# A change to a kernel

A Trainium2 kernel in raw Bass. Each change is traced through the code before it is run; then its result is given, and at the end why.

## The inputs

From the reference program:

~~~python
D_MODEL = 1024
BATCH = 1
SEQ = 512
DEPTH = 4
N_MIXERS = 3
N_NSA = (DEPTH + 2) // 3
N_SGU = (DEPTH + 1) // 3
N_POOL = DEPTH // 3
RMS_EPS = 1e-6
LN_EPS = 1e-5
NEG_INF = -1e30
FORCE_SCORE = 1e9
NSA_HEADS = 16
NSA_KV_GROUPS = 4
NSA_HPG = NSA_HEADS // NSA_KV_GROUPS
NSA_HEAD_DIM = D_MODEL // NSA_HEADS
CMP_BLOCK = 32
CMP_STRIDE = 16
CMP_HIDDEN = 4 * NSA_HEAD_DIM
SEL_BLOCK = 64
SEL_TOPN = 16
WINDOW = 512
NSA_QBLOCK = 64
NSA_IN = NSA_HEADS * NSA_HEAD_DIM + 6 * NSA_KV_GROUPS * NSA_HEAD_DIM + 3 * NSA_HEADS
ROPE_THETA = 500000.0
ROPE_DIM = NSA_HEAD_DIM // 4
SGU_GROUPS = 8
SGU_WIDTH = D_MODEL
SGU_GROUP_DIM = SGU_WIDTH // SGU_GROUPS
SGU_CHUNK = 128
POOL_WINDOWS = (2, 4, 8, 16)
POOL_GROUPS = len(POOL_WINDOWS)
POOL_WIDTH = D_MODEL
POOL_GROUP_DIM = POOL_WIDTH // POOL_GROUPS
FFN_HIDDEN = -(-8 * D_MODEL // (3 * 256)) * 256
kernel_name = 'hybrid_nsa_gmlp_pool_swiglu_trunk'
~~~

The reference program's inputs, by name, type and shape:

~~~text
x: float32 [1, 512, 1024]
positions: int32 [1, 512]
mix_norm: float32 [4, 1024]
ffn_norm: float32 [4, 1024]
final_norm: float32 [1024]
nsa_w_in: float32 [2, 1024, 2608]
nsa_cmp_pos_k: float32 [2, 32, 64]
nsa_cmp_k_w1: float32 [2, 2048, 256]
nsa_cmp_k_w2: float32 [2, 256, 64]
nsa_cmp_pos_v: float32 [2, 32, 64]
nsa_cmp_v_w1: float32 [2, 2048, 256]
nsa_cmp_v_w2: float32 [2, 256, 64]
nsa_w_out: float32 [2, 1024, 1024]
sgu_w_in: float32 [1, 1024, 2048]
sgu_ln_g: float32 [1, 1024]
sgu_ln_b: float32 [1, 1024]
sgu_w_s: float32 [1, 8, 128, 128]
sgu_b_s: float32 [1, 8, 128]
sgu_w_out: float32 [1, 1024, 1024]
pool_w_in: float32 [1, 1024, 1024]
pool_w_grp: float32 [1, 4, 256, 256]
pool_scale: float32 [1, 1024]
pool_w_out: float32 [1, 1024, 1024]
ffn_w_gate_up: float32 [4, 1024, 5632]
ffn_w_down: float32 [4, 2816, 1024]
~~~

## The kernel

This version passes the check below. Parts that the changes do not touch are left out, as marked.

~~~python
from contextlib import ExitStack
import numpy as np
import concourse.bass as bass
from concourse import mybir
F32 = mybir.dt.float32
F32R = mybir.dt.float32r
BF16 = mybir.dt.bfloat16
I32 = mybir.dt.int32
ALU = mybir.AluOpType
ACT = mybir.ActivationFunctionType
AX = mybir.AxisListType
P = 128
S = 512
D = 1024
MT = D // P
TT = S // P
HEADS, GROUPS, DH = 16, 4, 64
NCMP = 32
HIDDEN_TILES = 22
PARTS = (8, 8, 6)
BW = 1024
RING = 4
# ... lines 23 to 29 stand in the diff
MIXERS = (("nsa", 0), ("sgu", 0), ("pool", 0), ("nsa", 1))
MIX_BLOCKS = {"nsa": 38, "sgu": 25, "pool": 18}
FFN_BLOCKS = 2 * HIDDEN_TILES + MT * len(PARTS)
(KC, VC, KS, KWIN, W1K, W1V, W2, Q, GATE, V, NSA_OUT) = (0, 2, 4, 6, 8, 12, 16, 17, 25, 26, 30)
# ... lines 34 to 39 left out
PAR = {}
_at = 0
for _name, _n in (("gn", 9 * MT), ("ln_g", MT), ("ln_b", MT), ("pool_scale", MT), ("pos", 2 * 2 * 16),
                  ("invf", 1), ("anyvalid", 1), ("corr", 4 * POOL_PAD)):
# ... lines 44 to 51 stand in the diff
        self.mix, self.ffn, self.nsa = [], [], []
# ... lines 53 to 66 left out
    def part_block(self, l, p):
        up = self.ffn[l] + sum(2 * n + MT for n in PARTS[:p])
# ... lines 69 to 74 stand in the diff
    with ctx:
        def sb(name, shape, dt):
            return ctx.enter_context(nc.sbuf_tensor(name, shape, dt))
# ... lines 78 to 84 stand in the diff
        w_lo = sb("w_lo", [P, RING, BW], F32R)
        hid_hi = sb("hid_hi", [P, MT, S], F32R)
        hid_lo = sb("hid_lo", [P, MT, S], F32R)
        mix_hi = sb("mix_hi", [P, MT, S], F32R)
        mix_lo = sb("mix_lo", [P, MT, S], F32R)
        big = sb("big", [P, 2 * GROUPS * KCW], F32)
        tmp = sb("tmp", [P, 4, S], F32)
        rstat = sb("rstat", [P, S + 2 * TT], F32)
        vstat = sb("vstat", [P, S + 2 * TT], F32)
        work = sb("work", [P, 2, S], F32)
        work2 = sb("work2", [P, 2, S], F32)
        rope = sb("rope", [P, 2, S], F32)
        sm_hi = sb("sm_hi", [P, GROUPS, 4 * DH], F32R)
        sm_lo = sb("sm_lo", [P, GROUPS, 4 * DH], F32R)
        par = sb("par", [P, PAR_COLS], F32)
        ident = sb("ident", [P, P], F32)
        tril = sb("tril", [P, P], BF16)
        ones = sb("ones", [P, P], F32R)
# ... lines 103 to 109 stand in the diff
        vc_hi = sb("vc_hi", [P, DH], F32R)
# ... lines 111 to 128 stand in the diff
        cm_lo = mix_lo[:, :, :].rearrange("p (v k) t -> p v (k t)", v=2)
        kc2 = big[:, :].rearrange("p (v g t) -> p v g t", v=2, g=GROUPS)
        qf = big[:, 0:MT * S].rearrange("p (m t) -> p m t", m=MT)
# ... lines 132 to 139 left out
        bias_t = work[:, :, :].rearrange("p a b -> p (a b)")
        bs_t = work2[:, :, :].rearrange("p a b -> p (a b)")
# ... lines 142 to 147 stand in the diff
        def tile(t, m):
            return t[:, m, :] if type(m) is int else t[:, bass.ds(m, 1), :].rearrange("p o t -> p (o t)")
        def g_of(n, m):
            return par[:, bass.ds(PAR["gn"] + n * MT + m, 1)]
# ... lines 152 to 158 left out
        block_done = sem("block_done")
        taken = sem("taken")
        xs_hi_ready, xs_lo_ready = sem("xs_hi_ready"), sem("xs_lo_ready")
# ... lines 162 to 167 left out
        con_ready, ones_ready, rope_step, rope_sin = (sem(n) for n in (
            "con_ready", "ones_ready", "rope_step", "rope_sin"))
        tab_ready = sem("tab_ready")
        rq_hi_ready, rq_lo_ready, swapped, rot_b, rotated = (sem(n) for n in (
            "rq_hi_ready", "rq_lo_ready", "swapped", "rot_b", "rotated"))
        kc_rows, key_hi_ready, key_lo_ready = sem("kc_rows"), sem("key_hi_ready"), sem("key_lo_ready")
        kc_pad = sem("kc_pad")
# ... lines 175 to 189 stand in the diff
            sem(n) for n in ("ws_masked", "bias_ready", "u_gelu", "mixed", "sv_ready", "mix_full",
                             "mix_hi_ready", "mix_lo_ready"))
        pool_step, d_full, d_hi, d_lo, y_hi, y_lo, z_pad = (sem(n) for n in (
            "pool_step", "d_full", "d_hi", "d_lo", "y_hi", "y_lo", "z_pad"))
        y_out = sem("y_out")
        norm_of_mixer = lambda l: 2 * l
        norm_of_ffn = lambda l: 2 * l + 1
        def wait_past(eng, sem_, value):
            if not (type(value) is int and value <= 0):
                eng.wait_ge(sem_, value)
# ... lines 200 to 224 left out
        def _(gp):
            def squares(n):
# ... lines 227 to 230 left out
                gp.tensor_tensor(work[:, 0, :], x[:, 0, :], x[:, 0, :], ALU.mult).then_inc(sq_step, 1)
                with gp.Fori(1, MT) as m:
                    wait_x(gp, n, m)
                    gp.wait_ge(sq_step, 2 * m + base - 1)
                    gp.tensor_tensor(work2[:, 0, :], tile(x, m), tile(x, m), ALU.mult).then_inc(sq_step, 1)
# ... lines 236 to 256 stand in the diff
                    group(g)
# ... lines 258 to 266 left out
        def _(act):
            def split(b, slot=None):
# ... lines 269 to 271 left out
                act.wait_ge(raw_full[k], 16 * (nth + 1) if nth is not None else (b - k) * 8 + 16)
                if not (type(b) is int and b < RING):
                    act.wait_ge(block_done, b - RING + 1)
                nc.scalar.activation(w_hi[:, slot, :], raw[:, k, :], ACT.Copy).then_inc(w_hi_ready, 1)
            def split_after(b, slot):
# ... lines 277 to 283 stand in the diff
            def root(n):
                act.wait_ge(var_ready, 2 * (n + 1))
                nc.scalar.activation(rstat[:, :], vstat[:, :], ACT.Sqrt).then_inc(std_ready, 1)
# ... lines 287 to 334 left out
            def nsa(l, a):
# ... lines 336 to 404 left out
                act.wait_ge(block_done, b + 1)
                for t in range(TT):
# ... lines 407 to 469 stand in the diff
                    group(g)
# ... lines 471 to 521 left out
            nc.scalar.activation(tril[:, :], con[:, CON["tril"]:CON["tril"] + P], ACT.Copy).then_inc(con_ready, 1)
            nc.scalar.activation(swap[:, :], con[:, CON["swap"]:CON["swap"] + P], ACT.Copy).then_inc(con_ready, 1)
            nc.scalar.activation(ident_b[:, :], con[:, CON["ident"]:CON["ident"] + P], ACT.Copy
                                 ).then_inc(con_ready, 1)
            nc.scalar.activation(causal_b[:, :], con[:, CON["causal"]:CON["causal"] + P], ACT.Copy
# ... lines 527 to 533 stand in the diff
            for b in range(AHEAD):
                split(b)
            act.wait_ge(rope_step, ROPE_STEPS)
            nc.scalar.activation(rope[:, 1, :], tmp[:, 1, :], ACT.Sin).then_inc(rope_sin, 1)
            nc.scalar.activation(rope[:, 0, :], tmp[:, 2, :], ACT.Sin).then_inc(rope_sin, 1)
# ... lines 539 to 551 left out
        def _(dve):
# ... lines 553 to 558 left out
                split(b + AHEAD, (slot + AHEAD) % RING)
# ... lines 560 to 566 stand in the diff
                nc.vector.tensor_tensor(sq_lo, work[:, 0, :], f32(sq_hi), ALU.subtract).then_inc(sq_lo_ready, 1)
            def rsqrt_steps(v, y, t, sem_, base):
                nc.vector.reciprocal(y, y).then_inc(sem_, 1)
# ... lines 570 to 646 left out
            def nsa(l, a):
# ... lines 648 to 758 left out
                b, slot = B + GATE, (B + GATE) % RING
                split_after(b, slot)
# ... lines 761 to 860 stand in the diff
                for half in range(2):
# ... lines 862 to 993 left out
            angle_step(10, nc.vector.tensor_scalar(turn, ang, float(np.pi / 2), None, ALU.add))
            angle_step(11, nc.vector.tensor_scalar(aux, turn, float(np.pi), -2.0 * float(np.pi), ALU.is_gt,
# ... lines 996 to 1002 stand in the diff
                if kind == "nsa":
# ... lines 1004 to 1017 left out
        def _(pe):
            def mm(out_, w, v, start, stop):
                return nc.tensor.matmul(out_, w, v, start=start, stop=stop)
            def mm3(out_, w, v, start, stop):
                mm(out_, w[0], v[0], start, False)
                mm(out_, w[0], v[1], False, False)
                return mm(out_, w[1], v[0], False, stop)
# ... lines 1025 to 1030 left out
            def project(b, slot, nk, mov, ready=None):
                open_block(b)
                for k in range(nk):
                    if ready is not None:
# ... lines 1035 to 1041 stand in the diff
                pe.wait_ge(sq_lo_ready, n + 1)
                if n == 0:
# ... lines 1044 to 1046 left out
                for t in range(TT):
                    mm(bank[5][:, 2 * t:2 * t + 2], sq_hi[:, bass.ts(t, P)], ones[:, 0:2], True, False)
                    last = mm(bank[5][:, 2 * t:2 * t + 2], sq_lo[:, bass.ts(t, P)], ones[:, 0:2], False, True)
# ... lines 1050 to 1083 left out
            def values(b0, banks, free, width=S):
                pe.wait_ge(taken, free)
                for j in range(4):
                    pe.wait_ge(w_lo_ready, b0 + j + 1)
# ... lines 1088 to 1094 stand in the diff
                B = plan.mix[l]
# ... lines 1096 to 1130 left out
                b, slot = B + GATE, (B + GATE) % RING
# ... lines 1132 to 1138 stand in the diff
                attention(l, a)
# ... lines 1140 to 1162 stand in the diff
                            mm(dst[:, bass.ts(j, NCMP)], q, kc_hi[:, bass.ds(g * NCMP, NCMP)], False, False)
                            last = mm(dst[:, bass.ts(j, NCMP)], q, kc_lo[:, bass.ds(g * NCMP, NCMP)], False, j == 3)
                    else:
                        br, j = (r - 1) // 4, (r - 1) % 4
                        q = q_st[:, j, bass.ts(t, P)]
                        width = P * (t + 1)
# ... lines 1169 to 1171 left out
                        mm(dst[:, 0:width], q, keys[1], False, False)
# ... lines 1173 to 1229 stand in the diff
                for k in range(MT):
# ... lines 1231 to 1255 left out
            def pool(l):
# ... lines 1257 to 1262 left out
                for i in range(2):
# ... lines 1264 to 1268 left out
                    for q in range(4):
# ... lines 1270 to 1274 left out
                        for c in range(2):
                            k = 2 * (2 * i + q // 2) + c
                            pe.wait_ge(d_lo, k + 1)
                            last = mm3(bank[q][:, :], wslot(slot, (2 * q + c) * P), hid(k), c == 0, c == 1)
                    last.then_inc(block_done, 1)
# ... lines 1280 to 1286 stand in the diff
                    nsa(l, a)
# ... lines 1288 to 1332 left out
        both = np.stack([gate, lin], axis=1)
# ... lines 1334 to 1343 left out
    def put(name, v, at=0):
# ... lines 1345 to 1358 left out
    half = ROPE_DIM // 2
# ... lines 1360 to 1367 left out
def _consts():
    con = np.zeros((P, CON_COLS), np.float32)
    r = np.arange(P)
    con[:, CON["ident"]:CON["ident"] + P] = np.eye(P)
    half = ROPE_DIM // 2
# ... lines 1373 to 1378 left out
    n = np.arange(P) % NCMP
# ... lines 1380 to 1386 stand in the diff
    from concourse.bass_utils import run_bass_kernel_spmd
    i = {k: np.asarray(v) for k, v in inputs.items()}
    plan = Plan(mixers)
# ... lines 1390 to 1405 left out
~~~

## The check

Each version is built for the chip and then run in the instruction-level simulator with its race detector on. The run must end, and the outputs must be finite and agree with the reference within bounds. A version can fail by a data race, a semaphore race, a deadlock, NaN or inf, wrong values, a read of memory that it has not written, or a refusal by the build. The simulator fills memory that was never written with NaN and refuses most reads of bytes that still belong to an earlier tile.

## Change 1, to the kernel above

~~~diff
--- before.py
+++ after.py
@@ -23,7 +23,6 @@
 RAW = 2
 AHEAD = RING - 1
 KCW = S + 16
-VW = DH + 2
 POOL_PAD = 16
 RMS_EPS, LN_EPS, NEG = 1e-6, 1e-5, -1e30
 ROPE_THETA, ROPE_DIM = 500000.0, 16
@@ -44,8 +43,8 @@
     PAR[_name] = _at
     _at += _n
 PAR_COLS = _at
-CON = {"ident": 0, "swap": 128, "causal": 256, "tril": 384, "cmask": 512, "blk": 512 + TT * P}
-CON_COLS = CON["blk"] + 4
+CON = {"ident": 0, "swap": 128, "causal": 256, "tril": 384, "cmask": 512, "end": 512 + TT * P}
+CON_COLS = CON["end"]
 class Plan:
     def __init__(self, mixers):
         self.mixers = mixers
@@ -69,6 +68,18 @@
         return up, up + 2 * PARTS[p]
     def norm_blocks(self, n):
         return self.out_block(n // 2) if n % 2 else self.part_block(n // 2 - 1, 2)[1]
+UNITS, PACKS = 9 * TT, 5 * TT
+def pack_end(s):
+    if not 0 <= s < UNITS:
+        return None
+    t, r = s // 9, s % 9
+    return 5 * t + r // 2 if r % 2 == 0 else None
+def pack_splits(c):
+    w = P if c % 5 == 0 else 2 * P * (c // 5 + 1)
+    return [(i, min(S, w - S * i)) for i in range(-(-w // S))]
+def splits_before(c):
+    return sum(len(pack_splits(i)) for i in range(c))
+SPLITS = splits_before(PACKS)
 def build(nc, x_in, positions, stream, params, consts, b_s, out, mixers=MIXERS):
     plan = Plan(mixers)
     ctx = ExitStack()
@@ -78,7 +89,7 @@
         def sem(name):
             return ctx.enter_context(nc.semaphore(name))
         x = sb("x", [P, MT, S], F32)
-        xs_hi = sb("xs_hi", [P, MT * S + 64], F32R)
+        xs_hi = sb("xs_hi", [P, MT, S], F32R)
         xs_lo = sb("xs_lo", [P, MT, S], F32R)
         raw = sb("raw", [P, RAW, BW], F32)
         w_hi = sb("w_hi", [P, RING, BW], F32R)
@@ -103,7 +114,6 @@
         swap = sb("swap", [P, P], F32R)
         ident_b = sb("ident_b", [P, P], BF16)
         causal_b = sb("causal_b", [P, P], BF16)
-        blk = sb("blk", [P, 4], F32R)
         cmask_b = sb("cmask_b", [P, TT, P], BF16)
         kc_hi = sb("kc_hi", [P, P], F32R)
         kc_lo = sb("kc_lo", [P, P], F32R)
@@ -111,18 +121,25 @@
         vc_lo = sb("vc_lo", [P, DH], F32R)
         gates = sb("gates", [P, TT, 3, HEADS], F32)
         nmax = sb("nmax", [P, 4, 4], F32)
-        den = sb("den", [P, 3, 4], F32)
-        wgt = sb("wgt", [P, 3, 4], F32)
+        den = sb("den", [P, 4], F32)
+        cden = sb("cden", [P, 2, 4], F32)
         bnst = sb("bnst", [P, TT, 2, 6], F32)
         mv = sb("mv", [P, TT, 2], F32)
         lstd = sb("lstd", [P, 4, TT], F32)
         bank = [ctx.enter_context(nc.psum_tensor(f"bank{i}", [P, S], F32)) for i in range(8)]
-        xh = xs_hi[:, 0:MT * S].rearrange("p (m t) -> p m t", m=MT)
-        val_hi = xs_hi[:, 0:TT * 8 * VW].rearrange("p (t n c) -> p t n c", t=TT, n=8)
-        val_lo = xs_hi[:, TT * 8 * VW:TT * 8 * (VW + DH)].rearrange("p (t n c) -> p t n c", t=TT, n=8)
-        q_st = xs_lo[:, 0:4, :]
-        pt_hi = xs_lo[:, 4:6, :]
-        pt_lo = xs_lo[:, 6:8, :]
+        q_st = xs_hi[:, 0:4, :]
+        q_by_half = q_st.rearrange("p (jj h) t -> p h jj t", h=2)
+        vs_hi = xs_hi[:, 4:6, :].rearrange("p a (k c) -> p (a k) c", k=2).rearrange(
+            "p t (b h d) -> p t b h d", b=2, h=2)
+        vs_lo = xs_hi[:, 6:8, :].rearrange("p a (k c) -> p (a k) c", k=2).rearrange(
+            "p t (b h d) -> p t b h d", b=2, h=2)
+        pt_hi = xs_lo[:, 0:4, :]
+        pt_lo = xs_lo[:, 4:8, :]
+        val = tmp
+        prob = [w[:, k, :] for w in (work, work2) for k in range(2)]
+        vcr_hi = sm_hi[:, 2:3, :].rearrange("p o (g d) -> p (o g) d", g=GROUPS)
+        vcr_lo = sm_lo[:, 2:3, :].rearrange("p o (g d) -> p (o g) d", g=GROUPS)
+        vcs_hi, vcs_lo = sm_hi[:, 3, 0:P], sm_lo[:, 3, 0:P]
         key_hi = hid_hi[:, :, :].rearrange("p (r g) t -> p r g t", r=2)
         key_lo = hid_lo[:, :, :].rearrange("p (r g) t -> p r g t", r=2)
         cm_hi = mix_hi[:, :, :].rearrange("p (v k) t -> p v (k t)", v=2)
@@ -142,6 +159,7 @@
         v_hi = hid_hi[:, :, :].rearrange("p m t -> p (m t)").rearrange("p (t c) -> p t c", t=TT)
         v_lo = hid_lo[:, :, :].rearrange("p m t -> p (m t)").rearrange("p (t c) -> p t c", t=TT)
         con = big[:, 0:CON_COLS]
+        diag = vstat[:, 0:4 * P].rearrange("p (k n) -> p k n", k=4)
         rrow, rcol = rstat[:, 0:S], rstat[:, S:S + 2 * TT].rearrange("p (t c) -> p t c", c=2)
         def f32(ap):
             return ap.bitcast(F32)
@@ -175,15 +193,16 @@
         cm_full, cm_hi_ready, cm_lo_ready = sem("cm_full"), sem("cm_hi_ready"), sem("cm_lo_ready")
         ch_full, ch_hi_ready = sem("ch_full"), sem("ch_hi_ready")
         kcmp_hi, vcmp_full, vcmp_hi, vcmp_lo = (sem(n) for n in ("kcmp_hi", "vcmp_full", "vcmp_hi", "vcmp_lo"))
-        vcb_zero, vcb_hi, vcb_lo, val_ones, val_hi_ready = (sem(n) for n in (
-            "vcb_zero", "vcb_hi", "vcb_lo", "val_ones", "val_hi_ready"))
+        vcr_ready = sem("vcr_ready")
         gate_ready = sem("gate_ready")
         q_hi_ready, q_lo_ready = sem("q_hi_ready"), sem("q_lo_ready")
-        score_ready, max_ready, prob_ready, prob_t, pt_hi_ready, pt_lo_ready, pv_done = (sem(n) for n in (
-            "score_ready", "max_ready", "prob_ready", "prob_t", "pt_hi_ready", "pt_lo_ready", "pv_done"))
-        cmax_ready = sem("cmax_ready")
-        o_step, den_step, o_sum, o_full, ot_ready, ot_hi_ready, ot_lo_ready = (sem(n) for n in (
-            "o_step", "den_step", "o_sum", "o_full", "ot_ready", "ot_hi_ready", "ot_lo_ready"))
+        score_ready, max_ready, cmax_ready, prob_ready, csum_ready, recip_ready = (sem(n) for n in (
+            "score_ready", "max_ready", "cmax_ready", "prob_ready", "csum_ready", "recip_ready"))
+        cwgt_ready, diag_ready = sem("cwgt_ready"), sem("diag_ready")
+        prob_t, pt_hi_ready, pt_lo_ready, pv_done = (sem(n) for n in (
+            "prob_t", "pt_hi_ready", "pt_lo_ready", "pv_done"))
+        vs_hi_ready, vs_lo_ready, vcs_hi_ready, vcs_lo_ready, o_hi_ready, o_lo_ready = (sem(n) for n in (
+            "vs_hi_ready", "vs_lo_ready", "vcs_hi_ready", "vcs_lo_ready", "o_hi_ready", "o_lo_ready"))
         v_gelu, ln_step, ln_var, ln_std, vn_ready, vn_hi, vn_lo = (sem(n) for n in (
             "v_gelu", "ln_step", "ln_var", "ln_std", "vn_ready", "vn_hi", "vn_lo"))
         ws_masked, bias_ready, u_gelu, mixed, sv_ready, mix_full, mix_hi_ready, mix_lo_ready = (
@@ -236,21 +255,31 @@
                     gp.wait_ge(sq_step, 2 * m + base)
                     gp.tensor_tensor(work[:, 0, :], work[:, 0, :], work2[:, 0, :], ALU.add).then_inc(sq_step, 1)
             def nsa(l, a):
-                gp.wait_ge(block_done, plan.mix[l] + GATE)
-                gp.wait_ge(swapped, 14 * (a + 1))
-                gp.memset(sm_hi[:, :, :].bitcast(F32), 0.0).then_inc(vcb_zero, 1)
-                gp.memset(sm_lo[:, :, :].bitcast(F32), 0.0).then_inc(vcb_zero, 1)
+                gp.wait_ge(vcmp_lo, a + 1)
+                for g in range(GROUPS):
+                    for j in range(4):
+                        for dst, src in ((vcr_hi, vc_hi), (vcr_lo, vc_lo)):
+                            nc.gpsimd.tensor_copy(dst[32 * j:32 * j + 32, g, :], f32(src[32 * g:32 * g + 32, :])
+                                                  ).then_inc(vcr_ready, 1)
                 def group(g):
-                    for t in range(TT):
-                        e = g * TT + (16 * a + t)
-                        gp.wait_ge(o_step, 3 * e + 2)
-                        gp.tensor_tensor(tmp[:, 3, 0:256], work[:, 0, 0:256], work[:, 0, 256:512], ALU.add
-                                         ).then_inc(o_sum, 1)
-                        gp.wait_ge(o_sum, e + 1)
-                        gp.wait_ge(o_step, 3 * e + 3)
-                        wait_past(gp, ot_ready, e)
-                        gp.tensor_tensor(work2[:, 0, 0:256], tmp[:, 3, 0:256], work[:, 1, 0:256], ALU.add
-                                         ).then_inc(o_full, 1)
+                    for s in range(UNITS):
+                        t, r = s // 9, s % 9
+                        u = g * UNITS + (TT * UNITS * a + s)
+                        if r == 0:
+                            e = g * TT + (16 * a + t)
+                            gp.wait_ge(recip_ready, u + 1)
+                            nc.gpsimd.tensor_tensor(cden[:, 1, :], gates[:, t, 0, bass.ds(g * 4, 4)], cden[:, 0, :],
+                                                    ALU.mult).then_inc(cwgt_ready, 1)
+                            gp.wait_ge(cwgt_ready, e + 1)
+                            pc = prob[s % 4][:, 0:P].rearrange("p (j n) -> p j n", j=4)
+                            nc.gpsimd.tensor_tensor(pc, pc, cden[:, 1, :].unsqueeze(2).broadcast_to([P, 4, NCMP]),
+                                                    ALU.mult).then_inc(diag_ready, 1)
+                        else:
+                            gp.wait_ge(recip_ready, u + 1)
+                            head = bass.ds(g * 4 + (r - 1) % 4, 1)
+                            nc.gpsimd.tensor_scalar(diag[:, s % 4, :], ident[:, :],
+                                                    gates[:, t, 1 + (r - 1) // 4, head], den[:, s % 4:s % 4 + 1],
+                                                    ALU.mult, ALU.mult).then_inc(diag_ready, 1)
                 if a == 0:
                     group(0)
                 with gp.Fori(1 if a == 0 else 0, GROUPS) as g:
@@ -277,7 +306,7 @@
                 split(b + AHEAD, (slot + AHEAD) % RING)
             def xs_high(n, m):
                 wait_x(act, n, m)
-                nc.scalar.activation(tile(xh, m), tile(x, m), ACT.Copy, scale=g_of(n, m)).then_inc(xs_hi_ready, 1)
+                nc.scalar.activation(tile(xs_hi, m), tile(x, m), ACT.Copy, scale=g_of(n, m)).then_inc(xs_hi_ready, 1)
             def sum_split(n):
                 act.wait_ge(sq_step, (2 * MT - 1) * (n + 1))
                 nc.scalar.activation(sq_hi, work[:, 0, :], ACT.Copy).then_inc(sq_hi_ready, 1)
@@ -407,63 +436,60 @@
                     nc.scalar.activation(gates[:, t, :, :].rearrange("p a b -> p (a b)"),
                                          bank[slot][:, 48 * t:48 * t + 48], ACT.Sigmoid,
                                          scale=rcol[:, t, 0:1]).then_inc(gate_ready, 1)
-                act.wait_ge(vcb_zero, 2 * (a + 1))
-                act.wait_ge(vcmp_hi, a + 1)
-                for g in range(GROUPS):
-                    for j in range(4):
-                        nc.scalar.activation(sm_hi[32 * j:32 * j + 32, g, DH * j:DH * j + DH],
-                                             f32(vc_hi[32 * g:32 * g + 32, :]), ACT.Copy).then_inc(vcb_hi, 1)
                 for j in range(4):
                     split_after(B + V + j, (B + V + j) % RING)
                 act.wait_ge(block_done, B + V + 4)
-                for t in range(TT):
-                    nc.scalar.activation(val_hi[:, t, :, 0:DH],
-                                         bank[(B + V + t) % RING][:, :].rearrange("p (n c) -> p n c", c=DH),
-                                         ACT.Copy, scale=rcol[:, t, 0:1]).then_inc(val_hi_ready, 1)
-                attention(a)
+                attention(l, a)
                 out_projection(l)
-            def attention(a):
+            def attention(l, a):
+                def stage_high(g, t):
+                    for h in range(2):
+                        nc.scalar.activation(q_by_half[64 * h:64 * h + 64, h, :, bass.ts(t, P)],
+                                             qf[64 * h:64 * h + 64, bass.ds(g * 2, 2), bass.ts(t, P)],
+                                             ACT.Copy, scale=DH ** -0.5).then_inc(q_hi_ready, 1)
+                    act.wait_ge(taken, plan.mix[l] + V + t + 1)
+                    for br in range(2):
+                        v = val[:, t, bass.ds((g + 4 * br) * DH, DH)].unsqueeze(1).broadcast_to([P, 2, DH])
+                        nc.scalar.activation(vs_hi[:, t, br, :, :], v, ACT.Copy).then_inc(vs_hi_ready, 1)
                 def group(g):
-                    u0 = g * 36
-                    for j in range(4):
-                        h = 64 * (j % 2)
-                        wait_past(act, pv_done, u0 + 144 * a)
-                        nc.scalar.activation(q_st[h:h + 64, j:j + 1, :], qf[h:h + 64, bass.ds(g * 2 + j // 2, 1), :],
-                                             ACT.Copy, scale=DH ** -0.5).then_inc(q_hi_ready, 1)
-                    for s in range(36 + 8):
-                        if 0 <= s - 2 < 36:
-                            k = s - 2
-                            u = u0 + (144 * a + k)
-                            width = P if k % 9 == 0 else P * (k // 9 + 1)
-                            act.wait_ge(prob_t, u + 1)
-                            if not (a == 0 and k < 2):
-                                wait_past(act, pv_done, u - 1)
-                            else:
-                                wait_past(act, pv_done, u0)
-                            nc.scalar.activation(pt_hi[:, k % 2, 0:width], bank[2 + k % 2][:, 0:width], ACT.Copy
-                                                 ).then_inc(pt_hi_ready, 1)
-                        if s < 36:
-                            u = u0 + (144 * a + s)
+                    wait_past(act, pv_done, g * PACKS + TT * PACKS * a)
+                    stage_high(g, 0)
+                    act.wait_ge(vcr_ready, 32 * (a + 1))
+                    vc = f32(vcr_hi[:, bass.ds(g, 1), :]).broadcast_to([P, 2, DH])
+                    nc.scalar.activation(vcs_hi.rearrange("p (h d) -> p h d", h=2), vc, ACT.Copy
+                                         ).then_inc(vcs_hi_ready, 1)
+                    for s in range(UNITS + 5):
+                        if s < UNITS:
+                            u = g * UNITS + (TT * UNITS * a + s)
                             width = P if s % 9 == 0 else P * (s // 9 + 1)
                             act.wait_ge(max_ready, u + 1)
-                            if a == 0 and s < 3:
-                                wait_past(act, prob_t, u0)
-                            else:
-                                wait_past(act, prob_t, u - 2)
                             if s % 9 == 0:
-                                nc.scalar.activation(tmp[:, s % 3, 0:P], tmp[:, s % 3, 0:P], ACT.Exp
+                                nc.scalar.activation(prob[s % 4][:, 0:P], prob[s % 4][:, 0:P], ACT.Exp
                                                      ).then_inc(prob_ready, 1)
                             else:
-                                nc.scalar.activation(tmp[:, s % 3, 0:width], bank[s % 2][:, 0:width], ACT.Exp,
-                                                     bias=nmax[:, s % 4, 0:1]).then_inc(prob_ready, 1)
-                        if s % 9 == 7 and s >= 16:
-                            t = (s - 16) // 9
-                            e = g * TT + (16 * a + t)
-                            act.wait_ge(ot_ready, e + 1)
-                            nc.scalar.activation(
-                                mix_hi[:, bass.ds(g * 2, 2), bass.ts(t, P)],
-                                bank[7][:, 0:256].rearrange("p (j q) -> p j q", j=2), ACT.Copy
-                            ).then_inc(ot_hi_ready, 1)
+                                wait_past(act, prob_t, u - 3)
+                                nc.scalar.activation(prob[s % 4][:, 0:width], bank[s % 2][:, 0:width], ACT.Exp,
+                                                     bias=nmax[:, s % 4, 0:1], accum_out=den[:, s % 4:s % 4 + 1]
+                                                     ).then_inc(prob_ready, 1)
+                        c = pack_end(s - 2)
+                        if c is not None:
+                            act.wait_ge(prob_t, g * UNITS + (TT * UNITS * a + s - 1))
+                            wait_past(act, pv_done, g * PACKS + (TT * PACKS * a + c - 1))
+                            for i, w in pack_splits(c):
+                                k = 2 * (c % 2) + i
+                                nc.scalar.activation(pt_hi[:, k, 0:w], bank[2 + k][:, 0:w], ACT.Copy
+                                                     ).then_inc(pt_hi_ready, 1)
+                        if s % 9 == 5 and s < 9 * (TT - 1):
+                            stage_high(g, s // 9 + 1)
+                        if s % 9 == 4 and s >= 13:
+                            t = (s - 13) // 9
+                            act.wait_ge(pv_done, g * PACKS + (TT * PACKS * a + 5 * (t + 1)))
+                            for h in range(2):
+                                nc.scalar.activation(
+                                    mix_hi[64 * h:64 * h + 64, bass.ds(g * 2, 2), bass.ts(t, P)],
+                                    bank[6 + t % 2][64 * h:64 * h + 64, :].rearrange(
+                                        "p (jj h q) -> p h jj q", jj=2, h=2)[:, h, :, :], ACT.Copy
+                                ).then_inc(o_hi_ready, 1)
                 if a == 0:
                     group(0)
                 with act.Fori(1 if a == 0 else 0, GROUPS) as g:
@@ -527,7 +553,6 @@
                                  ).then_inc(con_ready, 1)
             nc.scalar.activation(cmask_b[:, :, :].rearrange("p a b -> p (a b)"),
                                  con[:, CON["cmask"]:CON["cmask"] + TT * P], ACT.Copy).then_inc(con_ready, 1)
-            nc.scalar.activation(blk[:, :], con[:, CON["blk"]:CON["blk"] + 4], ACT.Copy).then_inc(con_ready, 1)
             act.wait_ge(par_full, 16)
             for m in range(MT):
                 xs_high(0, m)
@@ -560,7 +585,7 @@
             def xs_low(n, m, at):
                 dve.wait_ge(xs_hi_ready, at + 1)
                 nc.vector.scalar_tensor_tensor(out=tile(xs_lo, m), in0=tile(x, m), scalar=g_of(n, m),
-                                               in1=f32(tile(xh, m)), op0=ALU.mult, op1=ALU.subtract
+                                               in1=f32(tile(xs_hi, m)), op0=ALU.mult, op1=ALU.subtract
                                                ).then_inc(xs_lo_ready, 1)
             def sum_split(n):
                 dve.wait_ge(sq_hi_ready, n + 1)
@@ -761,100 +786,87 @@
                 dve.wait_ge(gate_ready, 4 * (a + 1))
                 nc.vector.tensor_scalar(gates[:, 0, 0, :], gates[:, 0, 0, :], col("anyvalid", 0), None, ALU.mult
                                         ).then_inc(taken, 1)
-                dve.wait_ge(vcb_zero, 2 * (a + 1))
-                dve.wait_ge(vcmp_lo, a + 1)
-                for g in range(GROUPS):
-                    for j in range(4):
-                        nc.vector.tensor_copy(sm_lo[32 * j:32 * j + 32, g, DH * j:DH * j + DH],
-                                              f32(vc_lo[32 * g:32 * g + 32, :])).then_inc(vcb_lo, 1)
                 for j in range(4):
                     split_after(B + V + j, (B + V + j) % RING)
                 dve.wait_ge(block_done, B + V + 4)
-                nc.vector.memset(f32(val_hi[:, :, :, DH:DH + 1]), 1.0).then_inc(val_ones, 1)
-                nc.vector.memset(f32(val_hi[:, :, :, DH + 1:DH + 2]), 0.0).then_inc(val_ones, 1)
                 for t in range(TT):
-                    dve.wait_ge(val_hi_ready, 4 * a + t + 1)
-                    psum = bank[(B + V + t) % RING][:, :].rearrange("p (n c) -> p n c", c=DH)
-                    nc.vector.scalar_tensor_tensor(out=val_lo[:, t, :, :], in0=psum, scalar=rcol[:, t, 0:1],
-                                                   in1=f32(val_hi[:, t, :, 0:DH]), op0=ALU.mult,
-                                                   op1=ALU.subtract).then_inc(taken, 1)
-                attention(a)
+                    nc.vector.tensor_scalar(val[:, t, :], bank[(B + V + t) % RING][:, :], rcol[:, t, 0:1], None,
+                                            ALU.mult).then_inc(taken, 1)
+                attention(l, a)
                 out_projection(l)
-            def attention(a):
+            def attention(l, a):
+                def stage_low(g, t):
+                    for h in range(2):
+                        dve.wait_ge(q_hi_ready, g * 2 * TT + (8 * TT * a + 2 * t + h + 1))
+                        nc.vector.scalar_tensor_tensor(
+                            out=q_by_half[64 - 64 * h:128 - 64 * h, h, :, bass.ts(t, P)],
+                            in0=qf[64 * h:64 * h + 64, bass.ds(g * 2, 2), bass.ts(t, P)], scalar=DH ** -0.5,
+                            in1=f32(q_by_half[64 * h:64 * h + 64, h, :, bass.ts(t, P)]), op0=ALU.mult,
+                            op1=ALU.subtract).then_inc(q_lo_ready, 1)
+                    for br in range(2):
+                        dve.wait_ge(vs_hi_ready, g * 2 * TT + (8 * TT * a + 2 * t + br + 1))
+                        v = val[:, t, bass.ds((g + 4 * br) * DH, DH)].unsqueeze(1).broadcast_to([P, 2, DH])
+                        nc.vector.tensor_tensor(vs_lo[:, t, br, :, :], v, f32(vs_hi[:, t, br, :, :]), ALU.subtract
+                                                ).then_inc(vs_lo_ready, 1)
                 def group(g):
-                    u0 = g * 36
-                    for j in range(4):
-                        h = 64 * (j % 2)
-                        dve.wait_ge(q_hi_ready, g * 4 + (16 * a + j + 1))
-                        nc.vector.scalar_tensor_tensor(
-                            out=q_st[64 - h:128 - h, j:j + 1, :], in0=qf[h:h + 64, bass.ds(g * 2 + j // 2, 1), :],
-                            scalar=DH ** -0.5, in1=f32(q_st[h:h + 64, j:j + 1, :]), op0=ALU.mult, op1=ALU.subtract
-                        ).then_inc(q_lo_ready, 1)
-                    for s in range(36 + 8):
-                        if s < 36:
-                            u = u0 + (144 * a + s)
+                    stage_low(g, 0)
+                    dve.wait_ge(vcs_hi_ready, g + (4 * a + 1))
+                    vc = f32(vcr_lo[:, bass.ds(g, 1), :]).broadcast_to([P, 2, DH])
+                    nc.vector.tensor_copy(vcs_lo.rearrange("p (h d) -> p h d", h=2), vc).then_inc(vcs_lo_ready, 1)
+                    for s in range(UNITS + 5):
+                        if s < UNITS:
+                            u = g * UNITS + (TT * UNITS * a + s)
                             width = P if s % 9 == 0 else P * (s // 9 + 1)
                             dve.wait_ge(score_ready, u + 1)
                             if s % 9 == 0:
                                 sc = bank[s % 2][:, 0:P].rearrange("p (j n) -> p j n", j=4)
-                                e = g * TT + (16 * a + s // 9)
                                 nc.vector.tensor_reduce(nmax[:, s % 4, :], sc, AX.X, ALU.max, negate=True
                                                         ).then_inc(cmax_ready, 1)
-                                dve.wait_ge(cmax_ready, e + 1)
-                                if a == 0 and s < 3:
-                                    wait_past(dve, prob_t, u0)
-                                else:
-                                    wait_past(dve, prob_t, u - 2)
+                                dve.wait_ge(cmax_ready, g * TT + (16 * a + s // 9 + 1))
+                                wait_past(dve, prob_t, u - 3)
                                 nc.vector.tensor_tensor(
-                                    tmp[:, s % 3, 0:P].rearrange("p (j n) -> p j n", j=4), sc,
+                                    prob[s % 4][:, 0:P].rearrange("p (j n) -> p j n", j=4), sc,
                                     nmax[:, s % 4, :].unsqueeze(2).broadcast_to([P, 4, NCMP]), ALU.add
                                 ).then_inc(max_ready, 1)
                             else:
                                 nc.vector.tensor_reduce(nmax[:, s % 4, 0:1], bank[s % 2][:, 0:width], AX.X,
                                                         ALU.max, negate=True).then_inc(max_ready, 1)
-                        if 0 <= s - 2 < 36:
-                            k = s - 2
-                            u = u0 + (144 * a + k)
-                            width = P if k % 9 == 0 else P * (k // 9 + 1)
-                            dve.wait_ge(pt_hi_ready, u + 1)
-                            nc.vector.tensor_tensor(pt_lo[:, k % 2, 0:width], bank[2 + k % 2][:, 0:width],
-                                                    f32(pt_hi[:, k % 2, 0:width]), ALU.subtract
-                                                    ).then_inc(pt_lo_ready, 1)
-                        if s >= 12 and (s - 12) % 9 == 0:
-                            evacuate(a, g, (s - 12) // 9)
-                        if s % 9 == 7 and s >= 16:
-                            t = (s - 16) // 9
-                            e = g * TT + (16 * a + t)
-                            dve.wait_ge(ot_hi_ready, e + 1)
-                            nc.vector.tensor_tensor(
-                                mix_lo[:, bass.ds(g * 2, 2), bass.ts(t, P)],
-                                bank[7][:, 0:256].rearrange("p (j q) -> p j q", j=2),
-                                f32(mix_hi[:, bass.ds(g * 2, 2), bass.ts(t, P)]), ALU.subtract
-                            ).then_inc(ot_lo_ready, 1)
+                        if 1 <= s <= UNITS:
+                            dve.wait_ge(prob_ready, g * UNITS + (TT * UNITS * a + s))
+                            if s % 9 == 1:
+                                e = g * TT + (16 * a + s // 9)
+                                wait_past(dve, cwgt_ready, e)
+                                nc.vector.tensor_reduce(
+                                    cden[:, 0, :], prob[(s - 1) % 4][:, 0:P].rearrange("p (j n) -> p j n", j=4),
+                                    AX.X, ALU.add).then_inc(csum_ready, 1)
+                                dve.wait_ge(csum_ready, e + 1)
+                                nc.vector.reciprocal(cden[:, 0, :], cden[:, 0, :]).then_inc(recip_ready, 1)
+                            else:
+                                d = den[:, (s - 1) % 4:(s - 1) % 4 + 1]
+                                nc.vector.reciprocal(d, d).then_inc(recip_ready, 1)
+                        c = pack_end(s - 2)
+                        if c is not None:
+                            for i, w in pack_splits(c):
+                                k = 2 * (c % 2) + i
+                                dve.wait_ge(pt_hi_ready, g * SPLITS + (TT * SPLITS * a + splits_before(c) + i + 1))
+                                nc.vector.tensor_tensor(pt_lo[:, k, 0:w], bank[2 + k][:, 0:w], f32(pt_hi[:, k, 0:w]),
+                                                        ALU.subtract).then_inc(pt_lo_ready, 1)
+                        if s % 9 == 5 and s < 9 * (TT - 1):
+                            stage_low(g, s // 9 + 1)
+                        if s % 9 == 4 and s >= 13:
+                            t = (s - 13) // 9
+                            for h in range(2):
+                                dve.wait_ge(o_hi_ready, g * 2 * TT + (8 * TT * a + 2 * t + h + 1))
+                                half = slice(64 * h, 64 * h + 64)
+                                nc.vector.tensor_tensor(
+                                    mix_lo[half, bass.ds(g * 2, 2), bass.ts(t, P)],
+                                    bank[6 + t % 2][half, :].rearrange("p (jj h q) -> p h jj q", jj=2, h=2)[:, h, :, :],
+                                    f32(mix_hi[half, bass.ds(g * 2, 2), bass.ts(t, P)]), ALU.subtract
+                                ).then_inc(o_lo_ready, 1)
                 if a == 0:
                     group(0)
                 with dve.Fori(1 if a == 0 else 0, GROUPS) as g:
                     group(g)
-            def evacuate(a, g, t):
-                e = g * TT + (16 * a + t)
-                dve.wait_ge(pv_done, g * 36 + (144 * a + 9 * (t + 1)))
-                heads = [bank[4 + r][:, 0:4 * VW].rearrange("p (j c) -> p j c", c=VW) for r in range(2)]
-                nc.vector.reciprocal(den[:, 0, :], bank[6][:, 256:260]).then_inc(den_step, 1)
-                nc.vector.reciprocal(den[:, 1, :], heads[0][:, :, DH]).then_inc(den_step, 1)
-                nc.vector.reciprocal(den[:, 2, :], heads[1][:, :, DH]).then_inc(den_step, 1)
-                dve.wait_ge(den_step, e * 4 + 3)
-                nc.vector.tensor_tensor(wgt[:, :, :], den[:, :, :], gates[:, t, :, bass.ds(g * 4, 4)], ALU.mult
-                                        ).then_inc(den_step, 1)
-                dve.wait_ge(den_step, e * 4 + 4)
-                wait_past(dve, o_full, e)
-                wide = [wgt[:, r, :].unsqueeze(2).broadcast_to([P, 4, DH]) for r in range(3)]
-                terms = [work[:, 1, 0:256], work[:, 0, 0:256], work[:, 0, 256:512]]
-                for r in (1, 2):
-                    nc.vector.tensor_tensor(terms[r].rearrange("p (j c) -> p j c", c=DH), heads[r - 1][:, :, 0:DH],
-                                            wide[r], ALU.mult).then_inc(o_step, 1)
-                nc.vector.tensor_tensor(terms[0].rearrange("p (j c) -> p j c", c=DH),
-                                        bank[6][:, 0:256].rearrange("p (j c) -> p j c", c=DH), wide[0], ALU.mult
-                                        ).then_inc(o_step, 1)
             def sgu(l):
                 B = plan.mix[l]
                 sum_split(norm_of_mixer(l))
@@ -996,7 +1008,7 @@
                                                    ALU.mult))
             angle_step(12, nc.vector.tensor_tensor(turn, turn, aux, ALU.add))
             angle_step(13, nc.vector.tensor_scalar(turn, turn, PI_F, -PI_F, ALU.min, ALU.max))
-            dve.wait_ge(con_ready, 7)
+            dve.wait_ge(con_ready, 6)
             dve.wait_ge(rope_sin, 2)
             a = 0
             for l, (kind, _) in enumerate(plan.mixers):
@@ -1035,7 +1047,7 @@
                         pe.wait_ge(ready[0], ready[1] + k + 1)
                     last = mm3(bank[slot][:, :], wslot(slot, k * P), mov(k), k == 0, k == nk - 1)
                 last.then_inc(block_done, 1)
-            xs = lambda k: (xh[:, k, :], xs_lo[:, k, :])
+            xs = lambda k: (xs_hi[:, k, :], xs_lo[:, k, :])
             hid = lambda k: (hid_hi[:, k, :], hid_lo[:, k, :])
             mix = lambda k: (mix_hi[:, k, :], mix_lo[:, k, :])
             def norm(n):
@@ -1088,7 +1100,7 @@
                     for kk in range(2):
                         k = 2 * j + kk
                         for t in range(TT):
-                            x_t = (xh[:, k, bass.ts(t, P)], xs_lo[:, k, bass.ts(t, P)])
+                            x_t = (xs_hi[:, k, bass.ts(t, P)], xs_lo[:, k, bass.ts(t, P)])
                             last = mm3(bank[banks[t]][:, :], x_t, wslot((b0 + j) % RING, kk * S, S), k == 0, k == 7)
                     last.then_inc(block_done, 1)
             def nsa(l, a):
@@ -1132,7 +1144,7 @@
                 open_block(b)
                 for t in range(TT):
                     for k in range(MT):
-                        last = mm3(bank[slot][:, 48 * t:48 * t + 48], (xh[:, k, bass.ts(t, P)], xs_lo[:, k, bass.ts(t, P)]),
+                        last = mm3(bank[slot][:, 48 * t:48 * t + 48], (xs_hi[:, k, bass.ts(t, P)], xs_lo[:, k, bass.ts(t, P)]),
                                    wslot(slot, k * 48, 48), k == 0, k == MT - 1)
                 last.then_inc(block_done, 1)
                 values(B + V, [(B + V + t) % RING for t in range(TT)], B + V)
@@ -1140,23 +1152,15 @@
                 out_projection(l)
             def attention(l, a):
                 pe.wait_ge(taken, plan.mix[l] + NSA_OUT)
-                pe.wait_ge(val_ones, 2 * (a + 1))
                 pe.wait_ge(key_hi_ready, 16 * (a + 1))
                 pe.wait_ge(key_lo_ready, 16 * (a + 1))
-                pe.wait_ge(vcb_hi, 16 * (a + 1))
-                pe.wait_ge(vcb_lo, 16 * (a + 1))
-                pe.wait_ge(con_ready, 7)
                 def scores(g, s):
                     t, r = s // 9, s % 9
                     dst = bank[s % 2]
-                    u = g * 36 + (144 * a + s)
-                    if a == 0 and s < 2:
-                        wait_past(pe, prob_ready, g * 36)
-                    else:
-                        wait_past(pe, prob_ready, u - 1)
-                    if s == 0:
-                        pe.wait_ge(q_lo_ready, g * 4 + (16 * a + 4))
+                    u = g * UNITS + (TT * UNITS * a + s)
+                    wait_past(pe, prob_ready, u - 1)
                     if r == 0:
+                        pe.wait_ge(q_lo_ready, g * 2 * TT + (8 * TT * a + 2 * (t + 1)))
                         mm(dst[:, 0:P], ident_b[:, :], cmask_b[:, t, :], True, False)
                         for j in range(4):
                             q = q_st[:, j, bass.ts(t, P)]
@@ -1173,57 +1177,54 @@
                         last = mm(dst[:, bass.ts(t, P)], ident_b[:, :], causal_b[:, :], False, True)
                     last.then_inc(score_ready, 1)
                 def turn(g, s):
-                    u = g * 36 + (144 * a + s)
-                    pe.wait_ge(prob_ready, u + 1)
-                    if a == 0 and s < 2:
-                        wait_past(pe, pt_lo_ready, g * 36)
+                    t, r = s // 9, s % 9
+                    c = 5 * t + (r + 1) // 2
+                    pe.wait_ge(diag_ready, g * UNITS + (TT * UNITS * a + s + 1))
+                    if r == 0 or r % 2:
+                        before = splits_before(c - 1) if c else splits_before(PACKS - 1) - SPLITS
+                        wait_past(pe, pt_lo_ready, g * SPLITS + (TT * SPLITS * a + before))
+                    if r == 0:
+                        last = nc.tensor.transpose(bank[2 + 2 * (c % 2)][:, 0:P], prob[s % 4][:, 0:P], ident[:, :])
                     else:
-                        wait_past(pe, pt_lo_ready, u - 1)
-                    for kb in range(1 if s % 9 == 0 else s // 9 + 1):
-                        last = nc.tensor.transpose(bank[2 + s % 2][:, bass.ts(kb, P)],
-                                                   tmp[:, s % 3, bass.ts(kb, P)], ident[:, :])
+                        for kb in range(t + 1):
+                            at = 2 * P * (kb % 2) + P * ((r - 1) % 2)
+                            last = mm(bank[2 + 2 * (c % 2) + kb // 2][:, at:at + P], prob[s % 4][:, bass.ts(kb, P)],
+                                      diag[:, s % 4, :], True, True)
                     last.then_inc(prob_t, 1)
-                def products(g, s):
-                    t, r = s // 9, s % 9
-                    pe.wait_ge(pt_lo_ready, g * 36 + (144 * a + s + 1))
-                    if r == 0:
-                        wait_past(pe, o_step, g * 12 + (48 * a + 3 * t))
-                        p = (pt_hi[:, s % 2, 0:P], pt_lo[:, s % 2, 0:P])
-                        v = [m[:, bass.ds(g, 1), :].rearrange("p o c -> p (o c)") for m in (sm_hi, sm_lo)]
-                        mm3(bank[6][:, 0:256], p, v, True, True)
-                        mm(bank[6][:, 256:260], p[0], blk[:, :], True, False)
-                        last = mm(bank[6][:, 256:260], p[1], blk[:, :], False, True)
+                def products(g, c):
+                    t, p = c // 5, c % 5
+                    k = 2 * (c % 2)
+                    pe.wait_ge(pt_lo_ready, g * SPLITS + (TT * SPLITS * a + splits_before(c + 1)))
+                    if p == 0:
+                        wait_past(pe, o_lo_ready, g * 2 * TT + (8 * TT * a + 2 * (t - 1)))
+                        if t == 0:
+                            pe.wait_ge(vcs_lo_ready, g + (4 * a + 1))
+                        for j in range(4):
+                            row = slice(NCMP * j, NCMP * j + NCMP)
+                            last = mm3(bank[6 + t % 2][:, bass.ts(j, P)], (vcs_hi[row, :], vcs_lo[row, :]),
+                                       (pt_hi[row, k, 0:P], pt_lo[row, k, 0:P]), j == 0, False)
                     else:
-                        br, j = (r - 1) // 4, (r - 1) % 4
-                        o = bank[4 + br][:, j * VW:(j + 1) * VW]
+                        br, pair = (p - 1) // 2, (p - 1) % 2
+                        if p == 1:
+                            pe.wait_ge(vs_lo_ready, g * 2 * TT + (8 * TT * a + 2 * (t + 1)))
                         for kb in range(t + 1):
-                            vh, vl = [v[:, kb, bass.ds(g + 4 * br, 1), :].rearrange("p o c -> p (o c)")
-                                      for v in (val_hi, val_lo)]
-                            mm(o, pt_hi[:, s % 2, bass.ts(kb, P)], vh, kb == 0, False)
-                            mm(o[:, 0:DH], pt_hi[:, s % 2, bass.ts(kb, P)], vl, False, False)
-                            last = mm(o, pt_lo[:, s % 2, bass.ts(kb, P)], vh, False, kb == t)
+                            v = [m[:, kb, br, :, :].rearrange("p h d -> p (h d)") for m in (vs_hi, vs_lo)]
+                            pt = [m[:, k + kb // 2, bass.ts(kb % 2, 2 * P)] for m in (pt_hi, pt_lo)]
+                            last = mm3(bank[6 + t % 2][:, bass.ts(pair, 2 * P)], v, pt, False, br == 1 and pair == 1 and kb == t)
                     last.then_inc(pv_done, 1)
                 def group(g):
-                    for s in range(36 + 8):
-                        if s < 36:
+                    for s in range(UNITS + 4):
+                        if s < UNITS:
                             scores(g, s)
-                        if 0 <= s - 2 < 36:
+                        if 0 <= s - 2 < UNITS:
                             turn(g, s - 2)
-                        if 0 <= s - 3 < 36:
-                            products(g, s - 3)
-                        if s >= 15 and (s - 15) % 9 == 0:
-                            e = g * TT + (16 * a + (s - 15) // 9)
-                            pe.wait_ge(o_full, e + 1)
-                            wait_past(pe, ot_lo_ready, e)
-                            for j in range(2):
-                                last = nc.tensor.transpose(bank[7][:, bass.ts(j, P)], work2[:, 0, bass.ts(j, P)],
-                                                           ident[:, :])
-                            last.then_inc(ot_ready, 1)
+                        if pack_end(s - 4) is not None:
+                            products(g, pack_end(s - 4))
                 if a == 0:
                     group(0)
                 with pe.Fori(1 if a == 0 else 0, GROUPS) as g:
                     group(g)
-                pe.wait_ge(ot_lo_ready, 16 * (a + 1))
+                pe.wait_ge(o_lo_ready, 8 * TT * (a + 1))
             def sgu(l):
                 B = plan.mix[l]
                 n = norm_of_mixer(l)
@@ -1280,7 +1281,7 @@
                 pe.wait_ge(taken, B + POOL_OUT)
                 pe.wait_ge(y_lo, 6)
                 out_projection(l)
-            pe.wait_ge(con_ready, 7)
+            pe.wait_ge(con_ready, 6)
             a = 0
             for l, (kind, _) in enumerate(plan.mixers):
                 if kind == "nsa":
@@ -1380,7 +1381,6 @@
     for t in range(TT):
         ok = (16 * n[None, :] + 31 <= P * t + r[:, None]) & (n[None, :] < 31)
         con[:, CON["cmask"] + P * t:CON["cmask"] + P * (t + 1)] = np.where(ok, 0.0, NEG)
-    con[:, CON["blk"]:CON["blk"] + 4] = (r[:, None] // NCMP == np.arange(4)[None, :])
     return con
 def kernel(mixers=MIXERS, **inputs):
     import concourse.bacc as bacc
~~~

### Trace

1. Diff in order.
- Constants: `VW` and `blk` go; `CON_COLS` shrinks by 4. `UNITS`=36, `PACKS`=20, and `SPLITS`=5+5+9+9=28.
- Buffers: `xs_hi` loses 64 columns. `q_st`, `vs_hi`, `vs_lo` lie in `xs_hi`, `pt_hi`/`pt_lo` in `xs_lo`. `val`=`tmp`, `prob`=four slots of `work`/`work2`, `vcr`/`vcs` in `sm` slots 2 and 3, `diag` in `vstat`.
- Semaphores: the `vcb`, `val_ones`, `o_step`, `ot` families go; `vcr`, `recip`, `cwgt`, `diag`, `vs`, `vcs`, `o_hi`, `o_lo` come.
- GpSimd: replicates `vc`, then scales the compressed probabilities or builds a diagonal.
- ACT and DVE: stage q and v per t, exp with `accum_out`, reciprocal, split packs, evacuate banks 6 and 7.
- PE: normalising turn matmuls, products by pack into `bank[6 + t % 2]`; `con_ready` 7 becomes 6.

2. Pack indices. `pack_end` gives r=0→5t, r=2→5t+1, r=8→5t+4. `turn` uses `c = 5 * t + (r + 1) // 2`, so r=1,2→5t+1 and r=7,8→5t+4. They agree. At t=2 the width is 768, split as (0,512),(1,256). `turn` puts kb=2 in `kb // 2`=1 at columns 0 and 128. `products` reads `pt[:, k + 1, 0:256]`, which matches.

3. Views. `q_by_half[.., h, jj]` is head 2jj+h, hi in partition half h and lo in the other, as before. `vs_hi` holds [t][br][2][64], two copies of v, so output rows 0–63 and 64–127 are equal. Evacuation takes half h for head 2jj+h into `mix_hi[64h.., 2g+jj]`. The mapping is right. `vcr[32j.., g]` takes `vc[32g..]`, and rows 32j+n of the turned tile are (j,n).

4. Could `xs_hi` be overwritten while still read? ACT first executes `act.wait_ge(block_done, B + V + 4)`, after the last values block. `stage_high` also waits `taken >= mix+V+t+1`. GATE leaves `taken` at B+26=B+V, and each `val` row adds one, so row t is present. DVE's `pt_lo` writes also follow its own wait on that block.

5. Slots of `prob`, `den`, `diag`. ACT at unit u waits `prob_t >= u-3`, so unit u-4 has been turned. That turn waited on `diag_ready` of u-4, so GpSimd's reads of `den` and PE's reads of `diag` and `prob` are over. GpSimd at u waits `recip_ready >= u+1`, after that exp. For r=0 DVE itself waits `prob_t >= u-3`. `cden[:, 0]` is guarded by `wait_past(dve, cwgt_ready, e)`. These reuses are ordered.

6. Deadlock by hand, g=0. PE step 2: scores(2) needs `prob_ready`≥1, then turn(0) needs `diag_ready`≥1, hence `recip_ready`≥1, which DVE gives at its step 1 after score 1. At step 4 PE needs pack 0's `pt_lo`, made at ACT/DVE step 2. In the middle, turn(18) (c=10) needs packs through 8; pack 8 ended at unit 15 and is split at step 17, while PE is at step 20. Last: products(19) runs at PE step 39, and evacuation t=3 at ACT step 40, inside `UNITS + 5`=41. No cycle appears.

7. Reuse between groups. For c=0 `before`=26-28=-2, so previous packs through 18, the last on that bank pair, are done. For c=1 it is 0, all of the previous group. `pt_hi` writes wait products through c-2. Banks 6/7 wait `o_lo_ready` at 2(t-1), t-2 evacuated. For g=0, a=0 the non-positive integers are skipped. All close on these counts.

8. Counts: `vcr_ready` 4·4·2=32; `q_lo`, `vs_lo`, `o_lo` 8 per group and 32 per layer, matching `8 * TT * (a + 1)`. `con_ready` loses exactly the `blk` increment.

9. Removed waits: GpSimd no longer waits `block_done` GATE or `swapped` 14 before touching `sm`. Does something use slots 2 and 3 through the Q rotation? The aliases of lines 132 to 139 are left out, so this stays open and carries no weight.

10. Operands. `turn` multiplies fp32 `prob` by fp32 `diag`, K=128; out[k,q]=prob[q,k]·w[q], correct. Each has `start` True in disjoint columns, and clearing bits does not clear data. GpSimd touches only SBUF. Its two pointer scalars are both F32.

11. The compressed products: `row = slice(NCMP * j, NCMP * j + NCMP)` and `mm3(bank[6 + t % 2][:, bass.ts(j, P)], (vcs_hi[row, :], ...), (pt_hi[row, k, 0:P], ...), j == 0, False)`. For j=0..3 the operands start at partitions 0, 32, 64, 96 with K=32, so the matmuls land in four row groups. All four write 128 output partitions of one bank, at columns 0, 128, 256, 384.

12. Are the accumulation bits right? j=0 clears the bank's bits in all four quadrants; j=1..3 have `start` False on clear columns and overwrite; the pair products then add. In order, the values are right.

13. What orders j=0's writes before j=1's? Between them stands no wait, only PE issue order; the sole increment is `last.then_inc(pv_done, 1)`. The Trainium skill's PSUM page says that different row tiles may not access one bank at the same time, that software must keep them apart, and that such pairs raised a collision even within one bank and quadrant. Its TensorE page says that row-tiled matmuls run concurrently, about 4 ns apart, and complete in order. Completion order therefore does not separate the accesses. Disjoint columns do not help, since the unit is the bank and quadrant.

14. Did the old code have this? It used `mm3(bank[6][:, 0:256], p, v, True, True)` with a block-diagonal `sm_hi`, K=128, one row tile. The block diagonal, its memsets and their waits are gone, so the exposure is new. It occurs on the first product, c=0, g=0.

15. Remaining: the pair products use K=128, one tiling; banks 2–5 get only K=128 turns. `vcs` rewrites follow `pv_done` of the whole previous group. Nothing else turns up.

16. Weighing: slots, counts and values close. The one found fault is four row tiles of PE writing bank 6 or 7 back to back with nothing between them, at the first compressed pack of the first layer. Forecast: an unordered PSUM bank conflict. The doubt is whether the detector treats PE matmuls as serial.

Verdict before the run: it fails with a data race (chance of passing: 42 in 100).

### Result

The version failed with a data race.

~~~text
PsumBankConflict: PSUM bank conflict (core 0): PE WRITE(bank6) and the earlier PE WRITE(bank6) both use PSUM bank 6, partitions 0-31, and nothing orders them: the earlier instruction is PE instruction #845 and engine PE is only synchronized with PE instructions through #837. PSUM collision: two Tensor Engine matmuls from different row tiles (stationary operands at SBUF partitions 0 and 32, tiling mode 32x128) write the same PSUM bank quadrant (partitions 0-127 and 0-127) without ordering. The PE array runs different row tiles of one tiling mode concurrently; on trn2 this is NRT error 1004 (PSUM_COLLISION) at 4 or more fp32 columns per matmul and silently wrong sums at 1-2 columns.
Prior Instruction I-11228 :  PE Matmult out=[dt.float32@bank6_set:[[512, 128], [1, 128]]] in=[dt.float32r@xs_lo_set:[[4096, 32], [1, 128]], dt.float32r@sm_lo_set+768:[[1024, 32], [1, 128]]] start_tensor_calc=False stop_tensor_calc=False tile_size=(32, 128) tile_position=(0, 0) 
Current Instruction I-11229 :  PE Matmult out=[dt.float32@bank6_set+128:[[512, 128], [1, 128]]] in=[dt.float32r@xs_lo_set+131072:[[4096, 32], [1, 128]], dt.float32r@sm_hi_set+33536:[[1024, 32], [1, 128]]] start_tensor_calc=False stop_tensor_calc=False tile_size=(32, 128) tile_position=(32, 0) 
~~~

## Trying a fix

Steps 11 to 13 found it: #845, I-11228, is the third matmul of `mm3` for j=0 (`sm_lo_set+768`, tile (0, 0)); I-11229 opens j=1 (`sm_hi_set+33536` = 32·1024+768, tile (32, 0)). With these four row tiles kept, each j needs completion of the one before; banks offer no alternative.

~~~diff
--- before.py
+++ after.py
@@ -195,4 +195,5 @@
         kcmp_hi, vcmp_full, vcmp_hi, vcmp_lo = (sem(n) for n in ("kcmp_hi", "vcmp_full", "vcmp_hi", "vcmp_lo"))
         vcr_ready = sem("vcr_ready")
+        row_done = sem("row_done")
         gate_ready = sem("gate_ready")
         q_hi_ready, q_lo_ready = sem("q_hi_ready"), sem("q_lo_ready")
@@ -1202,9 +1203,14 @@
                         for j in range(4):
                             row = slice(NCMP * j, NCMP * j + NCMP)
+                            if j:
+                                pe.wait_ge(row_done, g * 3 * TT + (12 * TT * a + 3 * t + j))
                             last = mm3(bank[6 + t % 2][:, bass.ts(j, P)], (vcs_hi[row, :], vcs_lo[row, :]),
                                        (pt_hi[row, k, 0:P], pt_lo[row, k, 0:P]), j == 0, False)
+                            if j < 3:
+                                last.then_inc(row_done, 1)
                     else:
                         br, pair = (p - 1) // 2, (p - 1) % 2
                         if p == 1:
+                            pe.wait_ge(pv_done, g * PACKS + (TT * PACKS * a + c))
                             pe.wait_ge(vs_lo_ready, g * 2 * TT + (8 * TT * a + 2 * (t + 1)))
                         for kb in range(t + 1):
~~~

Each of the first three row tiles now signals `row_done` from its last matmul, and the next waits: 3 per t, 12 per group, 48 per layer. The `pv_done` wait at p=1 also finishes the fourth tile before the K=128 products. Both counts come from PE work already issued, so neither wait can deadlock. The change's semaphore total rises only to that of the code it replaced. Later layers and the open `sm` slots of step 9 could still hide a fault. Chance of passing: 77 in 100.

The patched version passed the check.

In the simulator (it was not run on a chip) the patched version passes, so ordering the row tiles cures the reported conflict. The `pv_done` wait before the K=128 pair products was not tested alone, and the message speaks of row tiles of one tiling mode, so that wait may be more order than needed. Overlap among the four row tiles is given up. Padding each `vcs` slice with zeros to K=128 would put the four products on one row tile.

## Why change 1 failed

The rule is in the Trainium skill's PSUM page and in the message: different row tiles of one tiling mode may not write one bank and quadrant at once, and software must order them. Disjoint columns do not help. Before the change, a zero-padded block-diagonal `sm_hi` with K=128 kept each compressed product on one row tile.

A chip would meet the fault too: the message gives NRT error 1004 on trn2 at four or more fp32 columns per matmul, and 128 are written here. Not run on a chip.

The trace in hindsight. Steps 11 and 13 decided it, and both hold: the first names the four row groups, the second finds no wait between them. Recounts hold, among them `SPLITS` 5+5+9+9=28, `before` 26-28=-2 and turn(18) needing packs through 8. Step 9 rested on left-out lines and was left open. The patched version still copies into slot 2 without the removed waits, and passes, so the simulator finds no race there. The closing doubt, whether the detector treats PE matmuls as serial, is settled: not across row tiles of one tiling mode. Step 12's sums, right if in order, fit the passing run, and no second fault showed.

To carry over. When matmuls take their operands from slices of fewer than 128 partitions, list each matmul's start partition, tiling mode and output bank: different row tiles of one tiling mode writing the same bank quadrant need ordering between them, even at disjoint columns.
